# Reordering the output-projection units, spreading the w_out splits, moving the early expert-weight loads and re-placing the x1 tiles around the router tail

A Trainium2 kernel in Tile, reviewed for correctness before it was run.

## The reference

~~~python
import math
import jax, jax.numpy as jnp
from jax import lax
import numpy as np
D_MODEL = 1024
BATCH = 1
SEQ = 1024
DEPTH = 1
N_HEADS_ATTN = 8
HEAD_DIM = 64
D_ATTN = N_HEADS_ATTN * HEAD_DIM
Q_BLOCK = 128
D_SSM = D_MODEL // 2
SSM_GROUP = 16
N_SSM_GROUPS = D_SSM // SSM_GROUP
SSM_STATE = 64
DT_MIN = 1e-3
DT_MAX = 1e-1
N_EXPERT_GROUPS = 4
EXPERTS_PER_GROUP = 8
N_EXPERTS = N_EXPERT_GROUPS * EXPERTS_PER_GROUP
TOP_K = 2
D_EXPERT = D_MODEL // 4
D_IN_PROJ = 3 * D_ATTN + N_HEADS_ATTN + D_SSM + 2 * D_MODEL
EPS = 1e-6
NEG_INF = -1e30
kernel_name = "hybrid_fox_s5_hier_moe_block"
def _rmsnorm(x, g):
    xf = x.astype(jnp.float32)
    y = xf * lax.rsqrt(jnp.mean(xf * xf, axis=-1, keepdims=True) + EPS)
    return (y * g.astype(jnp.float32)).astype(x.dtype)
def _forgetting_attention(q, k, v, f_logit):
    b, s, h, d = q.shape
    n_blk = s // Q_BLOCK
    log_f = jax.nn.log_sigmoid(f_logit.astype(jnp.float32))
    cum = jnp.cumsum(log_f, axis=1).transpose(0, 2, 1)
    qf = q.astype(jnp.float32).transpose(0, 2, 1, 3) * (d ** -0.5)
    kf = k.astype(jnp.float32).transpose(0, 2, 1, 3)
    vf = v.astype(jnp.float32).transpose(0, 2, 1, 3)
    q_blk = qf.reshape(b, h, n_blk, Q_BLOCK, d).transpose(2, 0, 1, 3, 4)
    c_blk = cum.reshape(b, h, n_blk, Q_BLOCK).transpose(2, 0, 1, 3)
    pos = jnp.arange(s, dtype=jnp.int32)
    p_blk = pos.reshape(n_blk, Q_BLOCK)
    def one_block(args):
        qb, cb, pb = args
        logits = jnp.einsum('bhqd,bhkd->bhqk', qb, kf) + cb[..., :, None] - cum[:, :, None, :]
        causal = pos[None, :] <= pb[:, None]
        logits = jnp.where(causal, logits, NEG_INF)
        p = jax.nn.softmax(logits, axis=-1)
        return jnp.einsum('bhqk,bhkd->bhqd', p, vf)
    o = lax.map(one_block, (q_blk, c_blk, p_blk))
    return o.transpose(1, 0, 3, 2, 4).reshape(b, s, h, d).astype(v.dtype)
def _linear_combine(a, b):
    a1, b1 = a
    a2, b2 = b
    return a2 * a1, a2 * b1 + b2
def _s5(u, A_re, A_im, log_dt, B_re, B_im, C_re, C_im, D_skip, w_glu):
    f32 = jnp.float32
    b, s, _ = u.shape
    uf = u.astype(f32).reshape(b, s, N_SSM_GROUPS, SSM_GROUP)
    A = lax.complex(A_re.astype(f32), A_im.astype(f32))
    dt = jnp.exp(log_dt.astype(f32))[:, None]
    A_bar = jnp.exp(A * dt)
    Bm = lax.complex(B_re.astype(f32), B_im.astype(f32))
    B_bar = ((A_bar - 1.0) / A)[..., None] * Bm
    Bu = jnp.einsum('bsgc,gpc->bsgp', uf.astype(jnp.complex64), B_bar)
    A_seq = jnp.broadcast_to(A_bar, Bu.shape)
    _, state = lax.associative_scan(_linear_combine, (A_seq, Bu), axis=1)
    Cm = lax.complex(C_re.astype(f32), C_im.astype(f32))
    y = jnp.real(jnp.einsum('gcp,bsgp->bsgc', Cm, state))
    y = y + D_skip.astype(f32).reshape(N_SSM_GROUPS, SSM_GROUP) * uf
    y = jax.nn.gelu(y.reshape(b, s, D_SSM))
    y = y * jax.nn.sigmoid(y @ w_glu.astype(f32))
    return y.astype(u.dtype)
def _hier_moe(x, w_rg, b_rg, w_re, b_re, w_gate, w_up, w_down):
    f32 = jnp.float32
    b, s, d = x.shape
    t = b * s
    xt = x.reshape(t, d)
    g_prob = jax.nn.softmax((xt @ w_rg).astype(f32) + b_rg.astype(f32), axis=-1)
    g_top, g_sel = lax.top_k(g_prob, 1)
    e_logits = ((xt @ w_re).astype(f32) + b_re.astype(f32)).reshape(t, N_EXPERT_GROUPS, EXPERTS_PER_GROUP)
    idx = jnp.broadcast_to(g_sel[:, :, None], (t, 1, EXPERTS_PER_GROUP))
    e_in = jnp.take_along_axis(e_logits, idx, axis=1)[:, 0]
    e_prob = jax.nn.softmax(e_in, axis=-1)
    e_top, e_idx = lax.top_k(e_prob, TOP_K)
    w = g_top * e_top / jnp.sum(e_top, axis=-1, keepdims=True)
    expert_id = g_sel * EXPERTS_PER_GROUP + e_idx
    combine = jnp.sum(jax.nn.one_hot(expert_id, N_EXPERTS, dtype=f32) * w[..., None], axis=1).astype(x.dtype)
    y = jnp.zeros_like(xt)
    for e in range(N_EXPERTS):
        h = jax.nn.silu(xt @ w_gate[e]) * (xt @ w_up[e])
        y = y + combine[:, e:e + 1] * (h @ w_down[e])
    return y.reshape(b, s, d)
def setup_inputs(seed: int = 0) -> dict:
    key = jax.random.key(seed)
    ks = jax.random.split(key, 32)
    f32 = jnp.float32
    nrm = lambda k, shape, scale: (jax.random.normal(k, shape, f32) * scale)
    L = DEPTH
    x = jax.random.normal(ks[0], (BATCH, SEQ, D_MODEL), f32)
    norm_mix_g = 1.0 + nrm(ks[1], (L, D_MODEL), 0.02)
    w_in = nrm(ks[2], (L, D_MODEL, D_IN_PROJ), D_MODEL ** -0.5)
    b_forget = jnp.broadcast_to(jnp.linspace(1.0, 6.0, N_HEADS_ATTN, dtype=f32), (L, N_HEADS_ATTN)) + nrm(ks[3], (L, N_HEADS_ATTN), 0.1)
    q_norm_g = 1.0 + nrm(ks[4], (L, HEAD_DIM), 0.02)
    k_norm_g = 1.0 + nrm(ks[5], (L, HEAD_DIM), 0.02)
    ssm_A_re = -0.5 + nrm(ks[6], (L, N_SSM_GROUPS, SSM_STATE), 0.01)
    ssm_A_im = jnp.pi * jnp.arange(SSM_STATE, dtype=f32)[None, None, :] + nrm(ks[7], (L, N_SSM_GROUPS, SSM_STATE), 0.01)
    ssm_log_dt = jax.random.uniform(ks[8], (L, N_SSM_GROUPS), f32, math.log(DT_MIN), math.log(DT_MAX))
    ssm_B_re = nrm(ks[9], (L, N_SSM_GROUPS, SSM_STATE, SSM_GROUP), (2 * SSM_GROUP) ** -0.5)
    ssm_B_im = nrm(ks[10], (L, N_SSM_GROUPS, SSM_STATE, SSM_GROUP), (2 * SSM_GROUP) ** -0.5)
    ssm_C_re = nrm(ks[11], (L, N_SSM_GROUPS, SSM_GROUP, SSM_STATE), (2 * SSM_STATE) ** -0.5)
    ssm_C_im = nrm(ks[12], (L, N_SSM_GROUPS, SSM_GROUP, SSM_STATE), (2 * SSM_STATE) ** -0.5)
    ssm_D = nrm(ks[13], (L, D_SSM), 1.0)
    w_glu = nrm(ks[14], (L, D_SSM, D_SSM), D_SSM ** -0.5)
    w_proj_attn = nrm(ks[15], (L, D_ATTN, D_MODEL), D_ATTN ** -0.5)
    w_proj_ssm = nrm(ks[16], (L, D_SSM, D_MODEL), D_SSM ** -0.5)
    w_out = nrm(ks[17], (L, D_MODEL, D_MODEL), D_MODEL ** -0.5)
    norm_ffn_g = 1.0 + nrm(ks[18], (L, D_MODEL), 0.02)
    w_router_group = nrm(ks[19], (L, D_MODEL, N_EXPERT_GROUPS), D_MODEL ** -0.5)
    b_router_group = nrm(ks[20], (L, N_EXPERT_GROUPS), 0.01)
    w_router_expert = nrm(ks[21], (L, D_MODEL, N_EXPERTS), D_MODEL ** -0.5)
    b_router_expert = nrm(ks[22], (L, N_EXPERTS), 0.01)
    w_expert_gate = nrm(ks[23], (L, N_EXPERTS, D_MODEL, D_EXPERT), D_MODEL ** -0.5)
    w_expert_up = nrm(ks[24], (L, N_EXPERTS, D_MODEL, D_EXPERT), D_MODEL ** -0.5)
    w_expert_down = nrm(ks[25], (L, N_EXPERTS, D_EXPERT, D_MODEL), D_EXPERT ** -0.5)
    return {"x": x, "norm_mix_g": norm_mix_g, "w_in": w_in, "b_forget": b_forget,
            "q_norm_g": q_norm_g, "k_norm_g": k_norm_g,
            "ssm_A_re": ssm_A_re, "ssm_A_im": ssm_A_im, "ssm_log_dt": ssm_log_dt,
            "ssm_B_re": ssm_B_re, "ssm_B_im": ssm_B_im, "ssm_C_re": ssm_C_re, "ssm_C_im": ssm_C_im,
            "ssm_D": ssm_D, "w_glu": w_glu, "w_proj_attn": w_proj_attn, "w_proj_ssm": w_proj_ssm,
            "w_out": w_out, "norm_ffn_g": norm_ffn_g,
            "w_router_group": w_router_group, "b_router_group": b_router_group,
            "w_router_expert": w_router_expert, "b_router_expert": b_router_expert,
            "w_expert_gate": w_expert_gate, "w_expert_up": w_expert_up, "w_expert_down": w_expert_down}
def reference(x, norm_mix_g, w_in, b_forget, q_norm_g, k_norm_g,
              ssm_A_re, ssm_A_im, ssm_log_dt, ssm_B_re, ssm_B_im, ssm_C_re, ssm_C_im,
              ssm_D, w_glu, w_proj_attn, w_proj_ssm, w_out, norm_ffn_g,
              w_router_group, b_router_group, w_router_expert, b_router_expert,
              w_expert_gate, w_expert_up, w_expert_down):
    b, s, _ = x.shape
    splits = np.cumsum([D_ATTN, D_ATTN, D_ATTN, N_HEADS_ATTN, D_SSM, D_MODEL]).tolist()
    for l in range(DEPTH):
        h = _rmsnorm(x, norm_mix_g[l])
        z = h @ w_in[l]
        q, k, v, f, u_ssm, g_attn, g_ssm = jnp.split(z, splits, axis=-1)
        q = _rmsnorm(q.reshape(b, s, N_HEADS_ATTN, HEAD_DIM), q_norm_g[l])
        k = _rmsnorm(k.reshape(b, s, N_HEADS_ATTN, HEAD_DIM), k_norm_g[l])
        v = v.reshape(b, s, N_HEADS_ATTN, HEAD_DIM)
        y_attn = _forgetting_attention(q, k, v, f + b_forget[l]).reshape(b, s, D_ATTN)
        y_ssm = _s5(u_ssm, ssm_A_re[l], ssm_A_im[l], ssm_log_dt[l], ssm_B_re[l], ssm_B_im[l],
                    ssm_C_re[l], ssm_C_im[l], ssm_D[l], w_glu[l])
        mixed = (jax.nn.sigmoid(g_attn) * (y_attn @ w_proj_attn[l])
                 + jax.nn.sigmoid(g_ssm) * (y_ssm @ w_proj_ssm[l]))
        x = x + mixed @ w_out[l]
        x = x + _hier_moe(_rmsnorm(x, norm_ffn_g[l]), w_router_group[l], b_router_group[l],
                          w_router_expert[l], b_router_expert[l],
                          w_expert_gate[l], w_expert_up[l], w_expert_down[l])
    return x
_drawn_inputs = setup_inputs
def setup_inputs(seed=0):
    import zlib
    import numpy as np
    out = dict(_drawn_inputs(seed))
    spreads = {}
    factors = {'norm_mix_g': 3.413,
     'q_norm_g': 5.862,
     'k_norm_g': 5.147,
     'ssm_A_re': 64.0,
     'ssm_B_im': 3.099,
     'ssm_C_re': 2.802,
     'ssm_C_im': 3.007,
     'b_router_group': 26.952,
     'b_router_expert': 20.531,
     'norm_ffn_g': 4.53}
    for name, (base, spread) in spreads.items():
        noise = np.random.default_rng([zlib.crc32(name.encode()), seed]).standard_normal(out[name].shape)
        drawn = base * np.exp(spread * noise) if base else spread * noise
        out[name] = __import__('jax').numpy.asarray(drawn.astype(out[name].dtype))
    for name, factor in factors.items():
        out[name] = (out[name] * factor).astype(out[name].dtype)
    return out
~~~

## The kernel before

This version passed the check below.

Parts that the change does not touch are left out, as marked.

~~~python
import itertools
import math
from contextlib import ExitStack
import concourse.bass as bass
import concourse.tile as tile
from concourse import mybir
from concourse.masks import make_identity
from concourse._compat import with_exitstack
F32 = mybir.dt.float32
F32R = mybir.dt.float32r
BF16 = mybir.dt.bfloat16
I32 = mybir.dt.int32
U32 = mybir.dt.uint32
AF = mybir.ActivationFunctionType
ALU = mybir.AluOpType
AX = mybir.AxisListType
P = 128
D = 1024
S = 1024
NT = S // P
KD = D // P
H = 8
DH = 64
G = 32
CG = 16
EPS = 1e-6
NEG = -1e30
MAGIC = 12582912.0
TWO_PI = 2.0 * math.pi
GB = 8
NE = 32
CAP = 96
SLOTS = 26
SLOTS2 = 9
SLOTSR = 9
NBLK = (S + CAP - 1) // CAP
@with_exitstack
def hybrid_block(ctx: ExitStack, tc: tile.TileContext, t, out):
    nc = tc.nc
    def pool(stack, name, bufs=1, side=None, space=None):
# ... lines 41 to 45 left out
        return stack.enter_context(tc.tile_pool(name=name, bufs=bufs, **kw))
    PSUM = bass.MemoryType.PSUM
# ... lines 48 to 50 left out
    def mmtile():
        return psA.tile([P, 512], F32, tag="A", name="psA_t")
    def smtile():
        return psB.tile([P, 512], F32, tag="B", name="psB_t")
# ... lines 55 to 57 left out
    def slot(name, shape=(S,), dt=F32, where=None):
        pl, n = where or (slab, SLOTS)
        return pl.tile([P] + list(shape), dt, tag="s4", name=name, bufs=n)
# ... lines 61 to 73 left out
    x_stack = ctx.enter_context(ExitStack())
    xp = pool(x_stack, "xp", 1, side="right")
    w_in3 = t["w_in"].rearrange("(k p) f -> p k f", p=P)
    def gate_load(g):
        raws = []
        for kh in range(2):
            raw = wu.tile([P, 2, 520], F32, name="raw_u", bufs=4).rearrange("p a b -> p (a b)")[:, 0:S].rearrange(
                "p (k f) -> p k f", k=4) if g < 2 else slot("raw_g", (4, 256))
            nc.sync.dma_start(raw, w_in3[:, 4 * kh:4 * kh + 4, 2056 + g * 256:2056 + g * 256 + 256])
            raws.append(raw)
        return raws
    def x_load(i):
        x_ = xp.tile([P, D], F32, name="x" if i < 4 else "x2", tag="x" if i < 4 else "uS", bufs=4)
        nc.sync.dma_start(x_, t["x"][i * P:(i + 1) * P, :])
        return x_
    gmix = cp.tile([P, KD], F32, name="gmix")
# ... lines 90 to 92 left out
    for k in range(0, KD, 2):
        raw_u.append(wu.tile([P, 2, 520], F32, name="raw_u", bufs=4))
        nc.sync.dma_start(raw_u[-1], w_in3[:, k:k + 2, 1536:2056])
    xs2 = [x_load(i) for i in range(4, NT)]
    dt = tp.tile([P, G], F32, name="dt")
    nc.sync.dma_start(dt, t["ssm_log_dt"].partition_broadcast(P))
    ap2 = tp.tile([G, 2, 2, 64], F32, name="ap2")
# ... lines 100 to 102 left out
    ident = cp.tile([P, P], F32, name="ident")
    make_identity(nc, ident)
    identb = cp.tile([P, P], BF16, name="identb")
    nc.vector.tensor_copy(identb, ident)
    mhalf = cp.tile([P, 4], F32, name="mhalf")
# ... lines 108 to 120 left out
    def gate_products(m, w, n):
# ... lines 122 to 129 left out
        ge = gev.tile([P, 512], F32, name="ge")
# ... lines 131 to 135 left out
    FL = fp.tile([64, S], F32, name="FL")
    FL, Fa = FL[0:H], FL[32:32 + H]
    halves = [slice(0, 512), slice(512, S)]
    def normalize(xs):
        for x_ in xs:
            junk = xp.tile([P, D], F32, name="junk")
            ss = xp.tile([P, 1], F32, name="ss", bufs=4)
            nc.scalar.activation(junk, x_, AF.Square, accum_out=ss)
            nc.vector.tensor_scalar(ss, ss, 1.0 / D, EPS, op0=ALU.mult, op1=ALU.add)
            rstd = xp.tile([P, 1], F32, name="rstd", bufs=4)
# ... lines 146 to 148 left out
    def turn_x(xs, k, hs):
        ps = smtile()
        for r in range(4):
            nc.tensor.transpose(ps[:, r * P:(r + 1) * P], xs[r][:, k * P:(k + 1) * P], ident)
# ... lines 153 to 171 left out
    def store_u(pu, pf, half):
        hs = halves[half]
        for m in range(4):
            dst = uS[m].rearrange("p t j -> p j t")[:, half * 64:half * 64 + 64, :]
            src = pu[m].rearrange("p (j t) -> p j t", t=8)
            if m % 2:
                nc.vector.tensor_copy(dst, src)
            else:
                nc.scalar.copy(dst, src)
        nc.scalar.copy(Fa[:, hs], pf[32:32 + H, :])
# ... lines 182 to 190 left out
    with tc.issue_after(power.ins):
        tri = cp.tile([P, P], F32, name="tri")
# ... lines 193 to 195 left out
        mask_s = cp.tile([P, 256], BF16, name="mask_s")
# ... lines 197 to 199 left out
        mask_m = cp.tile([P, P], BF16, name="mask_m")
# ... lines 201 to 203 left out
        bfor = cp.tile([H, 1], F32, name="bfor")
        nc.gpsimd.dma_start(bfor, t["b_forget"].rearrange("(p o) -> p o", o=1))
        gk2 = cp.tile([P, 1], F32, name="gk2")
        gqt = cp.tile([P, 1], F32, name="gqt")
# ... lines 208 to 210 left out
    xs = xs2
    pu, pf = [mmtile() for _ in range(4)], smtile()
    with tc.issue_after(first_half.ins), tc.issue_after(first_act.ins):
        normalize(xs)
# ... lines 215 to 217 left out
    def exp_acc(dst, src, shape, name):
        xc = tp.tile(shape, F32, name=name + "_x")
        n = tp.tile(shape, F32, name=name + "_n")
        q = tp.tile(shape, F32, name=name + "_q")
        s = tp.tile(shape, I32, name=name + "_s")
        nc.vector.tensor_scalar(xc, src, -87.0, 88.0, op0=ALU.max, op1=ALU.min)
        nc.vector.tensor_scalar(n, xc, 1.0 / math.log(2.0), MAGIC, op0=ALU.mult, op1=ALU.add)
        nc.vector.tensor_scalar(n, n, -MAGIC, None, op0=ALU.add)
# ... lines 226 to 237 left out
    Are = tp.tile([P, G], F32, name="Are")
    Aim = tp.tile([P, G], F32, name="Aim")
    ps = smtile()
    for a, dst in ((0, Are), (1, Aim)):
        nc.tensor.transpose(ps[:, a * G:(a + 1) * G],
                            ap2[:, a].rearrange("g o p -> g (o p)"), ident[0:G, 0:G])
        nc.vector.tensor_copy(dst, ps[:, a * G:(a + 1) * G])
    E = tp.tile([P, 9, G], F32, name="E")
    nc.vector.memset(E[:, 0, :], 1.0)
    rd = tp.tile([P, G], F32, name="rd")
# ... lines 248 to 251 left out
    ph = tp.tile([P, G], F32, name="ph")
    nc.vector.tensor_tensor(ph, Aim, dt, ALU.mult)
    nc.vector.tensor_scalar(ph, ph, 1.0 / TWO_PI, None, op0=ALU.mult)
    wt = tp.tile([P, G], F32, name="wt")
    wrap(ph, wt)
    nc.vector.tensor_scalar(ph, ph, -1.0, None, op0=ALU.mult)
    phh = sp.tile([P, G], F32, name="phh")
    phl = sp.tile([P, G], F32, name="phl")
# ... lines 260 to 263 left out
    qt = sp.tile([P, 1], F32, name="qt")
    nc.vector.memset(qt[0:64], 0.0)
    nc.vector.memset(qt[64:128], 0.25)
    sgn = sp.tile([P, 1], F32, name="sgn")
    nc.vector.memset(sgn[0:64], TWO_PI)
    nc.vector.memset(sgn[64:128], -TWO_PI)
    sg = sp.tile([P, 1], F32, name="sg")
    nc.vector.memset(sg[0:64], 1.0)
    nc.vector.memset(sg[64:128], -1.0)
    tn = tp.tile([P, 9, G], F32, name="tn")
    t2 = tp.tile([P, 9, G], F32, name="t2")
    t3 = tp.tile([P, 9, G], F32, name="t3")
# ... lines 276 to 280 left out
    U1 = tp.tile([P, 9, G], F32, name="U1")
    U2 = tp.tile([P, 9, G], F32, name="U2")
# ... lines 283 to 290 left out
    Cre = sp.tile([P, G, CG], F32, name="Cre")
    Cim = sp.tile([P, G, CG], F32, name="Cim")
    for nm, dst in (("ssm_C_re", Cre), ("ssm_C_im", Cim)):
        cin = tp.tile([P, 4, 2, 64], F32, name="cin", bufs=2)
        src = t[nm].rearrange("(b a) c p -> (a c) b p", a=8)
        nc.sync.dma_start(cin[:, :, 0, :], src)
        nc.sync.dma_start(cin[:, :, 1, :], src)
        ps = smtile()
        for b in range(4):
            nc.tensor.transpose(ps[:, b * P:(b + 1) * P],
                                cin[:, b].rearrange("q o p -> q (o p)"), ident)
        nc.scalar.copy(dst.rearrange("p g c -> p (g c)"), ps)
    Bre = tp.tile([P, G, CG], F32, name="Bre")
    Bim = tp.tile([P, G, CG], F32, name="Bim")
# ... lines 305 to 307 left out
    Dd = tp.tile([CG, G], F32, name="Dd")
    nc.sync.dma_start(Dd, t["ssm_D"].rearrange("(g c) -> c g", c=CG))
    D16 = sp.tile([CG, G, CG], F32, name="D16")
    nc.vector.tensor_tensor(D16, Dd.unsqueeze(2).to_broadcast([CG, G, CG]),
                            ident[0:CG, 0:CG].unsqueeze(1).to_broadcast([CG, G, CG]), ALU.mult)
    sc = [tp.tile([P, G], F32, name=f"sc{a}") for a in range(6)]
# ... lines 314 to 331 left out
    Bbr = sp.tile([P, G, CG], F32, name="Bbr")
    Bbi = sp.tile([P, G, CG], F32, name="Bbi")
    bt = tp.tile([P, G, CG], F32, name="bt")
# ... lines 335 to 342 left out
    Bst = sp.tile([P, G, CG], F32, name="Bst")
    nc.vector.tensor_copy(Bst[0:64], Bbr[0:64])
    nc.vector.tensor_copy(Bst[64:128], Bbi[64:128])
    U1r = sp.tile([P, G, 8], F32, name="U1r")
    U2r = sp.tile([P, G, 8], F32, name="U2r")
    U1g = sp.tile([P, G, 9], F32, name="U1g")
    U2g = sp.tile([P, G, 9], F32, name="U2g")
# ... lines 350 to 353 left out
    E8 = sp.tile([P, G], F32, name="E8")
    nc.vector.tensor_copy(E8, E[:, 8, :])
    j8 = sp.tile([P, P], F32, name="j8")
# ... lines 357 to 361 left out
    uS.extend(xp.tile([P, 8, P], F32, name="uS", tag="uS", bufs=4) for m in range(4))
    store_u(pu, pf, 0)
    pu, pf = [mmtile() for _ in range(4)], smtile()
    raw_gs = [gate_load(g) for g in range(2)]
    gates = {}
    def gate_run(m):
        g = m // 2
        if m % 2 == 0:
            if g + 1 not in gates and g + 1 < 8:
                gates[g + 1] = gate_split(raw_gs[g + 1])
            if g + 2 < 8:
# ... lines 373 to 387 left out
    def forget_sums():
        fl, fa = FL, Fa
        nc.vector.scalar_tensor_tensor(fa, fl, -1.0, fl, op0=ALU.mult, op1=ALU.max)
        nc.scalar.activation(fa, fa, AF.Exp, scale=-1.0)
        nc.scalar.activation(fa, fa, AF.Ln, bias=1.0)
        nc.vector.scalar_tensor_tensor(fl, fl, 0.0, fa, op0=ALU.min, op1=ALU.subtract)
        ones = fs.tile([H, S], F32, name="Fo")
        nc.gpsimd.memset(ones, 1.0)
        nc.gpsimd.dma_start(negF_d[:, 2, :], ones)
        nc.gpsimd.dma_start(negF_d[:, 3, :], ones)
        fm = fs.tile([H, S], F32, name="Fm")
# ... lines 399 to 404 left out
        negFh = fs.tile([H, S], F32R, name="Fh")
# ... lines 406 to 411 left out
    with ExitStack() as st:
# ... lines 413 to 415 left out
        Yg = up.tile([P, 8, 512], F32, name="Yg")
        wp2 = st.enter_context(tc.tile_pool(name="ssm_w", bufs=1, side="right", reuse_waits="tile"))
        uTs = []
        def load_u(b):
            uT = wp2.tile([P, GB, P], F32, name="uT", bufs=3)
# ... lines 421 to 428 left out
        for b in range(G // GB):
# ... lines 430 to 432 left out
            v = wp2.tile([P, GB, P], F32, name="v", tag="t1")
            w = wp2.tile([P, GB, P], F32, name="w", tag="t2")
            CO = wp2.tile([P, GB, P], F32, name="CO")
            SI = wp2.tile([P, GB, P], F32, name="SI")
# ... lines 437 to 446 left out
            HQ = wp2.tile([P, GB, 9, CG], F32, name="HQ")
            PT = wp2.tile([P, GB, 8, CG], F32, name="PT", tag="t4")
            tq = wp2.tile([P, GB, 9, CG], F32, name="tq", tag="t3")
# ... lines 450 to 458 left out
            Mt = wp2.tile([P, GB, P], F32, name="Mt")
            nc.gpsimd.memset(Mt, 0.0)
            Ka = wp2.tile([CG, GB, P], F32, name="Ka")
            for q4 in range(GB // 4):
                ps = smtile()
                for r in range(4):
                    g = q4 * 4 + r
# ... lines 466 to 474 left out
            def turn(dst, src, sl, op):
                zt = wp2.tile([P, 4, P], F32, name="zt", bufs=2)
# ... lines 477 to 481 left out
            zin = wp2.tile([P, GB, P], F32, name="zin")
            uT = uTs[b]
            for q4 in range(GB // 4):
                sl = slice(q4 * 4, q4 * 4 + 4)
                psp = smtile()
                for r in range(4):
                    g = q4 * 4 + r
# ... lines 489 to 491 left out
                Pm = wp2.tile([P, 4, P], F32, name="Pm")
                nc.scalar.copy(Pm, v4(psp))
                px = smtile()
                for r in range(4):
                    nc.tensor.matmul(px[:, r * P:(r + 1) * P], Pm[:, r, :], uT[:, q4 * 4 + r, :],
                                     start=True, stop=True)
                turn(zin[:, sl, :], v4(px), sl, ALU.subtract)
            rho = wp2.tile([P, GB, P], F32, name="rho", tag="t4")
            nc.vector.tensor_copy(rho, E8[:, gs].unsqueeze(2).to_broadcast([P, GB, P]))
            nc.vector.memset(rho[:, :, 0:1], 0.0)
            zc = wp2.tile([P, GB, P], F32, name="zc", tag="t2")
            nc.gpsimd.memset(zc[:, :, 0:1], 0.0)
            for q4 in range(GB // 4):
                sl = slice(q4 * 4, q4 * 4 + 4)
                rs = smtile()
                nc.vector.tensor_tensor_scan(rs, rho[:, sl].rearrange("p g j -> p (g j)"),
                                             zin[:, sl].rearrange("p g j -> p (g j)"),
                                             0.0, op0=ALU.mult, op1=ALU.add)
                turn(zc[:, sl, 1:P], v4(rs)[:, :, 0:P - 1], sl, ALU.add)
                ps = smtile()
                for r in range(4):
                    g = q4 * 4 + r
# ... lines 514 to 526 left out
    with ExitStack() as st:
# ... lines 528 to 536 left out
        yT = gp.tile([P, 4, S], F32, name="yT")
        yTh = gp.tile([P, 4, S], F32R, name="yTh")
        yTl = gp.tile([P, 4, S], F32R, name="yTl")
        for k in range(4):
            for half in range(2):
                ps = smtile()
                for r in range(4):
                    nc.tensor.transpose(ps[:, r * P:(r + 1) * P],
# ... lines 545 to 550 left out
        for m in range(4):
            ms = slice(m * P, m * P + P)
            for n in range(2):
                ns = slice(n * 512, n * 512 + 512)
                ps = smtile()
                for k in range(4):
                    wh, wl = [w_[:, k % 2, ms] for w_ in wgl_[k // 2]]
# ... lines 558 to 560 left out
                sgl = gp.tile([P, 512], F32, name="sgl", bufs=2)
                nc.scalar.activation(sgl, ps, AF.Sigmoid)
                yo = gp.tile([P, 512], F32, name="yo", bufs=2)
# ... lines 564 to 568 left out
    for m in range(12, 16):
        gate_run(m)
    def split_slot(nm, src, cols=slice(0, S), dst=None, where=None):
        raw = slot("yr" + nm, where=where)
        nc.sync.dma_start(raw[:, cols], src)
        yh, yl = dst or (slot("yh" + nm, dt=F32R, where=where), slot("yl" + nm, dt=F32R, where=where))
        nc.scalar.copy(yh[:, cols], raw[:, cols])
        nc.vector.tensor_tensor(yl[:, cols], raw[:, cols], f32(yh[:, cols]), ALU.subtract)
        return yh, yl
    def mixed_weights(a, mg):
        w3 = t["w_proj_attn" if a == 0 else "w_proj_ssm"].rearrange("(k p) f -> p k f", p=P)
        raw = slot("raw_m", (4, 256))
        nc.sync.dma_start(raw, w3[:, :, mg * P:mg * P + 256])
# ... lines 582 to 592 left out
    def mixed_group(ys, mg, wg, emit, grp, pss, by_tokens=False):
        ws, gts = wg
        for n, j in [(n, j) for n in range(2) for j in range(2)] if by_tokens else [(n, j) for j in range(2) for n in range(2)]:
            ns = slice(n * 512, n * 512 + 512)
            ps = pss[2 * j + n] if pss else mmtile()
            for k in grp:
                yh, yl = ys[k]
# ... lines 600 to 611 left out
    def mixed_ssm():
# ... lines 613 to 623 left out
        for mg in range(0, KD, 2):
            wg = wg if mg == 0 else mixed_weights(1, mg)
            yield from mixed_group(ys, mg, wg, emit, (0, 1, 2, 3), None)
    gev_stack.close()
    st = ctx.enter_context(ExitStack())
    ap_ = pool(st, "att", 1, side="right")
    sel = ap_.tile([P, 2, P], F32R, name="sel")
# ... lines 631 to 633 left out
    def run_all(*gens):
        live = [[g, n, lo, hi, 0] for g, n, lo, hi in gens]
        while live:
            x = min(live, key=lambda v: v[2] + (v[4] + 0.5) / v[1] * (v[3] - v[2]))
            try:
                next(x[0])
# ... lines 640 to 644 left out
    def proj_weights(pr):
        parts = []
        for k2 in range(0, KD, 2):
            wh = wq.tile([P, 2, 384], F32R, name="wqh", bufs=5)
            wl = wq.tile([P, 2, 384], F32R, name="wql", bufs=5)
            raw = wq.tile([P, 2, 3, P], F32, name="raw_q", bufs=2)
# ... lines 651 to 658 left out
    def new_pair(pr):
# ... lines 660 to 662 left out
        p_.V = ap_.tile([P, NT, 2, 2, 64], F32R, name="V", bufs=2)
# ... lines 664 to 671 left out
    def proj(p_, half):
        qk = slot("qk", (4, 256))
        ss = ap_.tile([P, 4, 4], F32, name="ss", bufs=2)
        rstd = ap_.tile([P, 4, 4], F32, name="rstd", bufs=2)
# ... lines 676 to 701 left out
    def prep(p_, half):
        qk = p_.qk
        ns = slice(half * 512, half * 512 + 512)
        pk = smtile()
        for r in range(4):
            nc.tensor.transpose(pk[:, r * P:(r + 1) * P], qk[:, r, 128:256], ident)
        pq = smtile()
        for r in range(4):
            nc.tensor.transpose(pq[:, r * P:(r + 1) * P], qk[:, r, 0:128], ident)
        yield
        for a in range(2):
            rows = slice(a * 64, a * 64 + 64)
            kx, ky = p_.KX[a], p_.KY[a]
            qx = ap_.tile([P, 512], F32R, tag="QX", name="QX", bufs=4)
            qy = ap_.tile([P, 512], F32R, tag="QY", name="QY", bufs=4)
# ... lines 717 to 726 left out
        for a in range(2):
            kx, qx = p_.KX[a], p_.QX[a, half]
            mx = ap_.tile([P, 2, 4], F32, name="mx", bufs=2)
            for r in range(4):
                i = half * 4 + r
                qs = slice(r * P, r * P + P)
                for c in range(half + 1):
                    valid = min(512, (i + 1) * P - c * 512)
                    n = max(256, valid)
                    ps = smtile()
                    diag = (c == half)
                    nc.tensor.matmul(ps[:, :n], qx[0:66, qs], kx[0:66, c * 512:c * 512 + n],
                                     start=True, stop=not diag)
                    if diag:
                        nc.tensor.matmul(ps[:, valid - P:valid], identb, mask_m,
                                         start=False, stop=True)
                    nc.vector.tensor_reduce(mx[:, c, r:r + 1], ps[:, :valid], axis=AX.X, op=ALU.max)
                yield
            if half:
                nc.vector.tensor_tensor(mx[:, 0, :], mx[:, 0, :], mx[:, 1, :], ALU.max)
            ps = smtile()
            nc.tensor.transpose(ps[0:4, 0:P], mx[:, 0, :], ident)
            mh = ap_.tile([4, P], F32R, name="mh", bufs=2)
            ml = ap_.tile([4, P], F32R, name="ml", bufs=2)
# ... lines 751 to 755 left out
    def attend(p_, c, last=None):
        nkt = 4 * c + 4
        yu = ap_.tile([P, 512], F32, name="yu", bufs=1)
        sums = []
        for a in range(2):
            kx, qx, ky, qy = p_.KX[a], p_.QX[a, c], p_.KY[a], p_.QY[a, c]
            acc = psA.tile([P, 512], F32, tag="A", name="acc")
            sm = ap_.tile([P, 512], F32, name="sm", bufs=2)
# ... lines 764 to 769 left out
            for kt in range(nkt):
                ks = slice(kt * P, kt * P + P)
                o0 = max(0, kt * P - c * 512)
                diag = kt >= 4 * c
                if 512 - o0 < 256:
                    o0 -= P
                    d0, dn = 0, 256
                else:
                    d0, dn = 128, 128
                n = 512 - o0
                ps = smtile()
                nc.tensor.matmul(ps[:, :n], ky[:, ks], qy[:, o0:], start=True, stop=False)
                if diag:
                    nc.tensor.matmul(ps[:, 0:dn], identb, mask_s[:, d0:d0 + dn], start=False, stop=False)
                nc.tensor.matmul(ps[:, :n], kx[0:68, ks], qx[0:68, o0:], start=False, stop=True)
                pH = ap_.tile([P, 512], F32R, name="pH", bufs=4)
                pL = ap_.tile([P, 512], F32R, tag="pL", name="pL", bufs=4)
                nc.scalar.activation(pH[:, :n], ps[:, :n], AF.Exp)
                pe = ap_.tile([P, 512], F32, name="pe", bufs=3) if kt else sm
# ... lines 789 to 792 left out
                late.append((kt, o0, n, pH, pL))
                if len(late) > 3:
                    values(*late.pop(0))
                yield
# ... lines 797 to 801 left out
            sh = ap_.tile([P, 512], F32R, name="sh", bufs=1)
            nc.scalar.copy(sh, sm)
            sl = ap_.tile([P, 512], F32R, tag="pL", name="sl", bufs=4)
            nc.vector.tensor_tensor(sl, sm, f32(sh), ALU.subtract)
            sums += [(a, sh), (a, sl)]
            yield
        ps = smtile() if last is not None else mmtile()
        for j, (a, v) in enumerate(sums):
            nc.tensor.matmul(ps, sel[:, a], v, start=(j == 0), stop=(j == 3))
# ... lines 811 to 824 left out
    for pr in range(4):
        if pr < 3:
            nxt = new_pair(pr + 1)
            run_all((attend(cur, 0), 10, 0.1, 1), (proj(nxt, 0), 12, 0, 1), (prep(cur, 1), 10, 0.25, 1))
            if pr < 2:
                run_all((attend(cur, 1), 18, 0.1, 1), (proj(nxt, 1), 12, 0, 1), (prep(nxt, 0), 10, 0.3, 1))
            else:
                fill = mixed_ssm()
                run_all((attend(cur, 1), 18, 0.1, 1), (proj(nxt, 1), 12, 0, 0.9), (prep(nxt, 0), 10, 0.3, 1),
                        (itertools.islice(fill, 5), 5, 0.9, 1.1))
            cur = nxt
        else:
            wq_stack.close()
            slab2 = pool(ctx, "slab2")
            S2 = (slab2, SLOTS2)
            y3 = []
            ya, wgs = [], []
            def ready_a():
                for k in range(3):
                    ya.append(split_slot("a", yaT_d[k * P:(k + 1) * P, :], where=S2))
                    yield
                for mg in (0, 2):
# ... lines 847 to 853 left out
    SR = (slabR, SLOTSR)
    S1 = (slab, SLOTS)
    mxw = [SR] * 4 + [S2] + [SR] * 3
    mxh, mxl = {}, {}
    def emit_a(m, ns, ps, gt):
# ... lines 859 to 861 left out
        for q in range(2):
            v = m // 4, 2 * n + q
            if m % 4 == 0:
                mxh[v] = slot("mxh", (4, 256), F32R)
                mxl[v] = slot("mxl", (4, 256), F32R, where=mxw.pop(0))
            mh, ml = mxh[v][:, m % 4], mxl[v][:, m % 4]
            gq = gt[:, q * 256:q * 256 + 256]
            nc.scalar.copy(mh, gq)
            nc.vector.tensor_tensor(ml, gq, f32(mh), ALU.subtract)
    def go(gen):
        for _ in gen:
            pass
    pss = [[mmtile() for _ in range(4)], [smtile() for _ in range(4)]]
    for q in range(2):
        go(mixed_group(ya, 2 * q, wgs[q], emit_a, (0, 1, 2), pss[q]))
    ya.append(split_slot("a", yaT_d[384:512, 0:512], slice(0, 512), y3.pop()))
    wo3 = t["w_out"].rearrange("(k p) f -> p k f", p=P)
    wos, wos_raw = {}, {}
    def out_loads(n):
        for c in range(len(wos_raw), len(wos_raw) + n):
            h, k2 = c // 4, c % 4
            raw = slot("raw_o", (2, 512), where=S2)
            tc.keep_in_program_order(nc.sync.dma_start(raw, wo3[:, 2 * k2:2 * k2 + 2, h * 512:h * 512 + 512]))
            wos_raw[h, k2] = raw
    def out_splits(n):
        for c in range(len(wos), len(wos) + n):
            raw = wos_raw[c // 4, c % 4]
            wh, wl = slot("woh", (2, 512), F32R), slot("wol", (2, 512), F32R)
            nc.scalar.copy(wh, raw)
            nc.vector.tensor_tensor(wl, raw, f32(wh), ALU.subtract)
            wos[c // 4, c % 4] = wh, wl
    def out_weights(n):
        out_loads(n)
        out_splits(n)
    wg = mixed_weights(0, 4)
    for q in range(2):
        go(mixed_group(ya, 2 * q, wgs[q], emit_a, (3,), pss[q]))
        if q == 0:
            wgn = mixed_weights(0, 6)
            out_weights(2)
    go(mixed_group(ya, 4, wg, emit_a, (0, 1, 2, 3), [mmtile() for _ in range(4)]))
    out_weights(3)
    go(mixed_group(ya, 6, wgn, emit_a, (0, 1, 2, 3), None, True))
    out_loads(3)
    rp = pool(ctx, "rout")
    gid = rp.tile([P, 4, 8], F32, name="gid")
    nc.gpsimd.iota(gid, pattern=[[1, 4], [0, 8]], base=0, channel_multiplier=0,
                   allow_small_or_imprecise_dtypes=True)
    gid = gid.rearrange("p a b -> p (a b)")
    trib = rp.tile([P, P], BF16, name="trib")
    nc.vector.tensor_copy(trib, tri)
    oneb = rp.tile([P, P], BF16, name="oneb")
    nc.vector.memset(oneb, 1.0)
    run = rp.tile([P, NE], BF16, name="run")
    nc.vector.memset(run, 0.0)
    iocap = rp.tile([P, CAP], F32, name="iocap")
    nc.gpsimd.iota(iocap, pattern=[[1, CAP]], base=0, channel_multiplier=0,
                   allow_small_or_imprecise_dtypes=True)
    place = rp.tile([P, 2], F32, name="place")
# ... lines 921 to 924 left out
    spot = rp.tile([P, NT, 2], I32, name="spot")
    ent = rp.tile([P, NT, 2, 2], F32, name="ent")
    for a in range(2):
        nc.gpsimd.iota(ent[:, :, a, 0:1], pattern=[[P, NT], [0, 1]], base=0, channel_multiplier=1,
                       allow_small_or_imprecise_dtypes=True)
    xn_d = tc.dram_tile([S, D], F32, name="xn_d")
    tbl_d = tc.dram_tile([NE * CAP * NBLK, 2], F32, name="tbl_d")
    def load_expert(e, raws, wd):
        if isinstance(e, int):
            sel = lambda ap: ap[e]
        else:
            sel = lambda ap: ap[bass.ds(e, 1)].rearrange("o a b -> (o a) b")
        wd3 = sel(t["w_expert_down"]).rearrange("(p j) f -> p j f", j=2)
# ... lines 938 to 980 left out
    ORDER = [(o % 4) * 8 + o // 4 for o in range(NE)]
    def place_of(nm, shape, tiles, c, where):
        def get():
            if c not in tiles:
                tiles[c] = slot(nm, shape, where=where)
            return tiles[c]
        return get
    RAW = [[S2] * 4, [S2] * 4, [S1] * 4, [S1] * 4, [S1, S1, SR, SR]]
    SET = [o % 5 for o in range(NE)]
    WD = [[S1] * 2, [SR] * 2, [SR] * 2, [S1] * 2, [S2, SR]]
    raw_t, wd_t, ws_t = {}, {}, {}
    ahead = [load_expert(ORDER[o], [place_of("raw_e", (4, 256), raw_t, (SET[o], q), RAW[SET[o]][q]) for q in range(4)],
                         [place_of("wd", (S,), wd_t, (o % 5, j), WD[o % 5][j]) for j in range(2)]) for o in range(NE)]
    got = []
    AHEAD = {0: [(0, 6)], 2: [(1, 6)], 8: [(2, 4)], 12: [(3, 6), (4, 2)], 14: [(4, 2)]}
    ix = rp.tile([CAP, NE], I32, name="ix")
    wts = rp.tile([CAP, NE], F32, name="wts")
    empty = rp.tile([P, NE], F32, name="empty")
    cnt = rp.tile([P, NE], F32, name="cnt")
    XG = []
    def rows_tile(where):
        XG.append(slot("XG", where=where) if where is SR else where.tile([P, S], F32, name="XG"))
        nc.gpsimd.memset(XG[-1], 0.0)
    ptab = mmtile()
    with ExitStack() as st:
        xp = pool(st, "x1p", 1, side="right")
        gfB = xp.tile([P, D], F32, name="gfB")
        nc.sync.dma_start(gfB, t["norm_ffn_g"].partition_broadcast(P))
        wrt = xp.tile([P, KD, 40], F32, name="wrt")
        nc.vector.memset(wrt[:, :, 4:8], 0.0)
        nc.sync.dma_start(wrt[:, :, 0:4], t["w_router_group"].rearrange("(k p) f -> p k f", p=P))
        nc.sync.dma_start(wrt[:, :, 8:40], t["w_router_expert"].rearrange("(k p) f -> p k f", p=P))
        gcol = xp.tile([P, KD], F32, name="gcol")
        nc.sync.dma_start(gcol, t["norm_ffn_g"].rearrange("(k p) -> p k", p=P))
        nc.vector.tensor_tensor(wrt, wrt, gcol.unsqueeze(2).to_broadcast([P, KD, 40]), ALU.mult)
        rbias = xp.tile([P, 40], F32, name="rbias")
        nc.vector.memset(rbias[:, 4:8], NEG)
        nc.sync.dma_start(rbias[:, 0:4], t["b_router_group"].partition_broadcast(P))
        nc.sync.dma_start(rbias[:, 8:40], t["b_router_expert"].partition_broadcast(P))
        x1s = {}
        def product(i, n):
            if i not in x1s:
                x1s[i] = slot("x1", where=(SR, S2)[i - NT + 2]) if i >= NT - 2 else xp.tile([P, D], F32, name="x1", bufs=2)
                nc.gpsimd.dma_start(x1s[i], t["x"][i * P:(i + 1) * P, :])
            x1 = x1s[i]
            ns = slice(n * 512, n * 512 + 512)
            ps = mmtile()
            for k in range(KD):
                if k == KD // 2:
                    yield
                mh, ml = [v[k // 4, i // 2][:, k % 4, i % 2 * P:i % 2 * P + P] for v in (mxh, mxl)]
                wh, wl = [v[:, k % 2, :] for v in wos[n, k // 2]]
                nc.tensor.matmul(ps, mh, wh, start=(k == 0), stop=False)
                nc.tensor.matmul(ps, mh, wl, start=False, stop=False)
                nc.tensor.matmul(ps, ml, wh, start=False, stop=(k == KD - 1))
            nc.vector.tensor_tensor(x1[:, ns], ps, x1[:, ns], ALU.add)
        def tail(i):
            order = [n for j, n in units if j == i]
            x1 = x1s[i]
            ts_ = slice(i * P, (i + 1) * P)
            junk = xp.tile([P, 512], F32, name="junk1", bufs=1)
            ss = xp.tile([P, 2], F32, name="ss1", bufs=5)
            apart = i >= NT // 2
            for h in range(2):
                if apart or h == 0:
                    pl = smtile()[:, 0:40]
                n = order[h]
                ps = smtile()
                for r in range(4):
                    k = n * 4 + r
                    nc.tensor.transpose(ps[:, r * P:(r + 1) * P], x1[:, k * P:(k + 1) * P], ident)
                xT = xp.tile([P, 4, P], F32, name="xT1", bufs=2)
                xf = xT.rearrange("p a b -> p (a b)")
                nc.scalar.copy(xf[:, 0:256], ps[:, 0:256])
                nc.vector.tensor_copy(xf[:, 256:512], ps[:, 256:512])
                nc.scalar.activation(junk, x1[:, n * 512:n * 512 + 512], AF.Square, accum_out=ss[:, h:h + 1])
                for r in range(4):
                    k = n * 4 + r
                    nc.tensor.matmul(pl, xT[:, r, :], wrt[:, k, :], start=((apart or h == 0) and r == 0),
                                     stop=((apart or h == 1) and r == 3))
                if h == 0:
                    if apart:
                        first = xp.tile([P, 40], F32, name="first", bufs=4)
                        nc.vector.tensor_copy(first, pl)
                    yield
            if apart:
                nc.vector.tensor_tensor(first, pl, first, ALU.add)
                pl = first
            nc.gpsimd.dma_start(out[ts_, :], x1)
            rstd = xp.tile([P, 1], F32, name="rstd1", bufs=2)
            nc.vector.tensor_tensor(rstd, ss[:, 0:1], ss[:, 1:2], ALU.add)
            nc.vector.tensor_scalar(rstd, rstd, 1.0 / D, EPS, op0=ALU.mult, op1=ALU.add)
            nc.gpsimd.tensor_tensor(rstd, rstd, mhalf[:, 0:1], ALU.pow)
            sm = lambda nm, n=1, dt_=F32: xp.tile([P, n], dt_, name=nm, bufs=2)
            lg = sm("lg", 40)
            nc.vector.scalar_tensor_tensor(lg, pl, rstd, rbias, op0=ALU.mult, op1=ALU.add)
            g8 = lg[:, 0:8]
            gm = sm("gm", 8)
            nc.vector.max(gm, g8)
            gi = xp.tile([P, 8], U32, name="gi")
            nc.vector.max_index(gi, gm, g8)
# ... lines 1082 to 1088 left out
            le = xp.tile([P, 32], F32, name="le")
            nc.vector.tensor_scalar(le, gid, gf, NEG, op0=ALU.not_equal, op1=ALU.mult)
            nc.vector.tensor_tensor(le, le, lg[:, 8:40], ALU.add)
            em = sm("em", 8)
            nc.vector.max(em, le)
            ei = xp.tile([P, 8], U32, name="ei")
            nc.vector.max_index(ei, em, le)
# ... lines 1096 to 1102 left out
            tes = [xp.tile([P, 2, NE], F32, name="te", bufs=4) for a in range(2)]
            for a in range(2):
                nc.vector.tensor_scalar(tes[a][:, 0, :], oh[a], ent[:, i, a, 0:1], None, op0=ALU.mult)
            yield
            pp = smtile()
            nc.tensor.matmul(pp[:, 0:32], trib, mb, start=True, stop=False)
            nc.tensor.matmul(pp[:, 0:32], oneb, run, start=False, stop=True)
# ... lines 1110 to 1118 left out
            jk = xp.tile([P, 32], F32, name="jk")
            for a in range(2):
# ... lines 1121 to 1124 left out
                at = xp.tile([P, CAP], F32, name="at", bufs=2)
                nc.vector.tensor_scalar(at, iocap, pos[:, a:a + 1], None, op0=ALU.is_equal)
                nc.tensor.matmul(ptab[0:CAP, 0:2 * NE], at, te.rearrange("p f e -> p (f e)"),
                                 start=(i == 0 and a == 0), stop=(i == NT - 1 and a == 1))
            nc.vector.scalar_tensor_tensor(spot[:, i, :], pos, float(NE), ef, op0=ALU.mult, op1=ALU.add)
            xn = xp.tile([P, D], F32, name="xn1", bufs=1)
            if i < NT - 1:
                nc.vector.scalar_tensor_tensor(xn, x1, rstd, gfB, op0=ALU.mult, op1=ALU.mult)
                nc.gpsimd.dma_start(xn_d[ts_, :], xn)
            else:
                a, b = slice(0, 512), slice(512, D)
                nc.vector.scalar_tensor_tensor(xn[:, a], x1[:, a], rstd, gfB[:, a], op0=ALU.mult, op1=ALU.mult)
                nc.scalar.activation(xn[:, b], x1[:, b], AF.Copy, scale=rstd)
                nc.gpsimd.tensor_tensor(xn[:, b], xn[:, b], gfB[:, b], ALU.mult)
                nc.sync.dma_start(xn_d[ts_, a], xn[:, a])
                ends["store"] = nc.sync.dma_start(xn_d[ts_, b], xn[:, b])
        ends = {}
        units = [(0, 0), (1, 0), (0, 1), (1, 1), (2, 0), (2, 1), (3, 0), (3, 1)] + [(i, n) for n in (1, 0) for i in range(4, NT)]
        tails = {}
        def behind_products(u):
            if 0 < u <= len(units):
                i = units[u - 1][0]
                next(tails.setdefault(i, tail(i)))
            if u > 1 and units[u - 2] in done:
                next(tails[units[u - 2][0]], None)
        done = [u for o, u in enumerate(units) if u[0] in [v[0] for v in units[:o]]]
        for u, (i, n) in enumerate(units):
            for o, m in AHEAD.get(u, ()):
                for _ in range(m):
                    r_ = next(ahead[o])
                got[o:] = [r_]
            if u == 8:
                rows_tile(SR)
                rows_tile(SR)
            pr = product(i, n)
            next(pr)
            if u == 1:
                out_splits(3)
            behind_products(u)
            for _ in pr:
                pass
        behind_products(len(units))
        behind_products(len(units) + 1)
        for _ in range(2):
            next(ahead[2])
        for _ in range(2):
            r_ = next(ahead[4])
        pc = smtile()
        nc.tensor.matmul(pc[:, 0:NE], oneb, run, start=True, stop=True)
        nc.vector.tensor_scalar(empty, pc[:, 0:NE], place[:, 0:1], place[:, 1:2], op0=ALU.is_le, op1=ALU.mult)
# ... lines 1175 to 1183 left out
    def turn_rows(xg):
        xh = mt.tile([P, KD, CAP], F32R, name="xh")
        xl = mt.tile([P, KD, CAP], F32R, name="xl")
        for kk in range(2):
            ps = smtile()
            for r in range(4):
                pe = nc.tensor.transpose(ps[:, r * CAP:(r + 1) * CAP], xg[0:CAP, kk * 4 + r::8], ident[0:CAP, 0:CAP])
# ... lines 1191 to 1205 left out
    def hidden(ps):
        si = mt.tile([CAP, 256], F32, name="si", bufs=1)
        nc.scalar.activation(si, ps[:, 0:256], AF.Silu)
        hh = mt.tile([CAP, 256], F32, name="hh", bufs=1)
        dve = nc.vector.tensor_tensor(hh, ps[:, 256:512], si, ALU.mult)
        yield dve
        ph = smtile()
        for j in range(2):
            nc.tensor.transpose(ph[:, j * CAP:(j + 1) * CAP], hh[:, j::2], ident[0:CAP, 0:CAP])
        hT = mt.tile([P, 2, CAP], F32, name="hT2")
        act = nc.scalar.copy(hT.rearrange("p a b -> p (a b)"), ph[:, 0:2 * CAP])
        yield hT, act
    def down(hT, wd, ix, wcol, apart=()):
        R = mt.tile([CAP, D], F32, name="R")
# ... lines 1220 to 1225 left out
        sc = nc.gpsimd.indirect_dma_start(out=out[:, :],
                                          out_offset=bass.IndirectOffsetOnAxis(ap=ix, axis=0),
                                          in_=R, in_offset=None, bounds_check=S - 1, oob_is_err=False,
                                          compute_op=ALU.add)
        for other in apart:
            tc.declare_no_dep(sc.ins, other.ins, reason="disjoint rows")
        return act, sc, pe
# ... lines 1233 to 1239 left out
    tick = em_.tile([P, 1], F32, name="tick")
# ... lines 1241 to 1267 left out
    for o in range(NE):
# ... lines 1269 to 1283 left out
        if behind:
            with after(pe):
                _, sc, pe = down(*behind, apart=scs[-3:])
            scs.append(sc)
            load(o + 4, 2)
# ... lines 1289 to 1296 left out
        w_now = w_next
    down(*behind, apart=scs[-3:])
    nblk = em_.tile([1, 2], F32, name="nblk")
    nc.vector.tensor_reduce(nblk[:, 0:1], cnt[0:1, :], axis=AX.X, op=ALU.max)
    nc.vector.tensor_scalar(nblk[:, 0:1], nblk[:, 0:1], 1.0 / CAP, 0.5 - 0.5 / CAP, op0=ALU.mult, op1=ALU.add)
    nc.vector.tensor_scalar(nblk[:, 1:2], nblk[:, 0:1], MAGIC, -MAGIC, op0=ALU.add, op1=ALU.add)
    cnti = em_.tile([1, NE + 1], I32, name="cnti")
# ... lines 1304 to 1307 left out
    with tc.If(nb > 1):
# ... lines 1309 to 1311 left out
        nc.gpsimd.dma_start(tbl_d.rearrange("(b p e) f -> p b (e f)", p=CAP, e=NE),
                            pad[0:CAP].rearrange("p e f -> p (e f)").unsqueeze(1).to_broadcast([CAP, NBLK, 2 * NE]))
        for i in range(NT):
            for a in range(2):
                nc.gpsimd.indirect_dma_start(
                    out=tbl_d[:, :], out_offset=bass.IndirectOffsetOnAxis(ap=spot[:, i, a:a + 1], axis=0),
                    in_=ent[:, i, a, :], in_offset=None)
        with tc.For_i(1, nb, 1) as b:
            with tc.For_i(0, NE, 1) as e:
                ne = nc.values_load(cnti[0:1, bass.ds(e, 1)], min_val=0, max_val=S)
                with tc.If(ne > b * CAP):
                    td = em_.tile([CAP, 2], F32, name="td")
                    nc.sync.dma_start(td, tb4[bass.ds(b, 1), :, bass.ds(e, 1), :].rearrange("b p e f -> (b p) (e f)"))
                    dx = em_.tile([CAP, 1], I32, name="dx")
# ... lines 1326 to 1334 left out
_INS = ["x", "norm_mix_g", "w_in", "b_forget", "q_norm_g", "k_norm_g",
# ... lines 1336 to 1339 left out
def kernel(**inputs):
# ... lines 1341 to 1345 left out
    for name in _INS:
        a = _np.ascontiguousarray(inputs[name])
        arrays[f"in_{name}"] = a
        args[name] = nc.dram_tensor(f"in_{name}", a.shape, mybir.dt.from_np(a.dtype),
                                    kind="ExternalInput").ap()[0]
    out = nc.dram_tensor("out_rows", (S, D), F32, kind="ExternalOutput").ap()
# ... lines 1352 to 1356 left out
~~~

## The change

The output projection now runs all four column-half-0 units of tokens 0–3 before their half-1 units. The last four `w_out` pieces can then be split one per unit instead of in a burst. Expert 1's early load is divided into four gate/up pieces at unit 4 and two down pieces at unit 11. This frees two right-slab slots for the `x1` tiles of token blocks 2 and 3. Every router tail now evacuates its first partial logits to SBUF, as the later blocks already did.

~~~diff
--- before.py
+++ after.py
@@ -899,9 +899,10 @@
         if q == 0:
             wgn = mixed_weights(0, 6)
             out_weights(2)
     go(mixed_group(ya, 4, wg, emit_a, (0, 1, 2, 3), [mmtile() for _ in range(4)]))
-    out_weights(3)
+    out_weights(2)
+    out_loads(1)
     go(mixed_group(ya, 6, wgn, emit_a, (0, 1, 2, 3), None, True))
     out_loads(3)
     rp = pool(ctx, "rout")
     gid = rp.tile([P, 4, 8], F32, name="gid")
@@ -991,9 +992,9 @@
     raw_t, wd_t, ws_t = {}, {}, {}
     ahead = [load_expert(ORDER[o], [place_of("raw_e", (4, 256), raw_t, (SET[o], q), RAW[SET[o]][q]) for q in range(4)],
                          [place_of("wd", (S,), wd_t, (o % 5, j), WD[o % 5][j]) for j in range(2)]) for o in range(NE)]
     got = []
-    AHEAD = {0: [(0, 6)], 2: [(1, 6)], 8: [(2, 4)], 12: [(3, 6), (4, 2)], 14: [(4, 2)]}
+    AHEAD = {0: [(0, 6)], 4: [(1, 4)], 8: [(2, 4)], 11: [(1, 2)], 12: [(3, 6), (4, 2)], 14: [(4, 2)]}
     ix = rp.tile([CAP, NE], I32, name="ix")
     wts = rp.tile([CAP, NE], F32, name="wts")
     empty = rp.tile([P, NE], F32, name="empty")
     cnt = rp.tile([P, NE], F32, name="cnt")
@@ -1019,9 +1020,9 @@
         nc.sync.dma_start(rbias[:, 8:40], t["b_router_expert"].partition_broadcast(P))
         x1s = {}
         def product(i, n):
             if i not in x1s:
-                x1s[i] = slot("x1", where=(SR, S2)[i - NT + 2]) if i >= NT - 2 else xp.tile([P, D], F32, name="x1", bufs=2)
+                x1s[i] = slot("x1", where=S2 if i == NT - 1 else SR) if i in (2, 3, NT - 2, NT - 1) else xp.tile([P, D], F32, name="x1", bufs=2)
                 nc.gpsimd.dma_start(x1s[i], t["x"][i * P:(i + 1) * P, :])
             x1 = x1s[i]
             ns = slice(n * 512, n * 512 + 512)
             ps = mmtile()
@@ -1039,12 +1040,10 @@
             x1 = x1s[i]
             ts_ = slice(i * P, (i + 1) * P)
             junk = xp.tile([P, 512], F32, name="junk1", bufs=1)
             ss = xp.tile([P, 2], F32, name="ss1", bufs=5)
-            apart = i >= NT // 2
             for h in range(2):
-                if apart or h == 0:
-                    pl = smtile()[:, 0:40]
+                pl = smtile()[:, 0:40]
                 n = order[h]
                 ps = smtile()
                 for r in range(4):
                     k = n * 4 + r
@@ -1055,18 +1054,15 @@
                 nc.vector.tensor_copy(xf[:, 256:512], ps[:, 256:512])
                 nc.scalar.activation(junk, x1[:, n * 512:n * 512 + 512], AF.Square, accum_out=ss[:, h:h + 1])
                 for r in range(4):
                     k = n * 4 + r
-                    nc.tensor.matmul(pl, xT[:, r, :], wrt[:, k, :], start=((apart or h == 0) and r == 0),
-                                     stop=((apart or h == 1) and r == 3))
+                    nc.tensor.matmul(pl, xT[:, r, :], wrt[:, k, :], start=(r == 0), stop=(r == 3))
                 if h == 0:
-                    if apart:
-                        first = xp.tile([P, 40], F32, name="first", bufs=4)
-                        nc.vector.tensor_copy(first, pl)
+                    first = xp.tile([P, 40], F32, name="first", bufs=4)
+                    nc.vector.tensor_copy(first, pl)
                     yield
-            if apart:
-                nc.vector.tensor_tensor(first, pl, first, ALU.add)
-                pl = first
+            nc.vector.tensor_tensor(first, pl, first, ALU.add)
+            pl = first
             nc.gpsimd.dma_start(out[ts_, :], x1)
             rstd = xp.tile([P, 1], F32, name="rstd1", bufs=2)
             nc.vector.tensor_tensor(rstd, ss[:, 0:1], ss[:, 1:2], ALU.add)
             nc.vector.tensor_scalar(rstd, rstd, 1.0 / D, EPS, op0=ALU.mult, op1=ALU.add)
@@ -1138,13 +1134,13 @@
                 nc.gpsimd.tensor_tensor(xn[:, b], xn[:, b], gfB[:, b], ALU.mult)
                 nc.sync.dma_start(xn_d[ts_, a], xn[:, a])
                 ends["store"] = nc.sync.dma_start(xn_d[ts_, b], xn[:, b])
         ends = {}
-        units = [(0, 0), (1, 0), (0, 1), (1, 1), (2, 0), (2, 1), (3, 0), (3, 1)] + [(i, n) for n in (1, 0) for i in range(4, NT)]
+        units = [(i, n) for n in range(2) for i in range(4)] + [(i, n) for n in (1, 0) for i in range(4, NT)]
         tails = {}
         def behind_products(u):
-            if 0 < u <= len(units):
-                i = units[u - 1][0]
+            for v in ([], [0], [1, 2])[u - 1] if 0 < u < 4 else [u - 1][:max(0, min(u, len(units) + 1 - u))]:
+                i = units[v][0]
                 next(tails.setdefault(i, tail(i)))
             if u > 1 and units[u - 2] in done:
                 next(tails[units[u - 2][0]], None)
         done = [u for o, u in enumerate(units) if u[0] in [v[0] for v in units[:o]]]
@@ -1157,10 +1153,10 @@
                 rows_tile(SR)
                 rows_tile(SR)
             pr = product(i, n)
             next(pr)
-            if u == 1:
-                out_splits(3)
+            if u < 4:
+                out_splits(1)
             behind_products(u)
             for _ in pr:
                 pass
         behind_products(len(units))
~~~

## The check

The check is the build for the chip, then a run in the instruction-level simulator with its race detector on. The run must end, and the outputs must be finite and agree with the reference within bounds. The ways it can end:

A. it passes
B. a data race: two accesses to the same memory (SBUF, PSUM or DRAM) that nothing orders, a PSUM bank conflict among them
C. a semaphore race: a wait that different increments can meet, or an increment or clear that is not ordered with a wait and can change what the wait sees
D. deadlock or hang: instructions wait on each other for ever, whether the build finds the cycle, the simulator stops, or the run times out
E. NaN or inf turns up in an output or on the way
F. wrong values: finite, but they differ from the reference by more than the check allows
G. a read of memory that was never written or still holds another tile's data, or an access out of bounds
H. the build refuses the kernel: no space, an operand or instruction that the hardware rules do not allow, or a check of the builder such as low-precision accumulation
I. the chip stops the program with an error

## The review, before the run

**Unit order and tails.** The new `units` are (0..3, 0), (0..3, 1), (4..7, 1), (4..7, 0).
- The new `for v in …` selects nothing at u=0 and u=1, unit 0 at u=2, units 1 and 2 at u=3, and `[u-1]` from u=4 to 16. At u=17 the slice is empty.
- Each unit is advanced once, after its product is complete.
- `done` holds units 4–7 and 12–15, so third stages run in block order 0..7. The `ptab` start/stop flags and the `run` order hold.

**w_out pieces.** Pieces 0–3 are split before the loop, and 4–7 at u=0..3 by `out_splits(1)`. The first use of `wos[1, *]` is unit 4. Safe.

**slab2, 9 slots.**
- At u=0: `mxl` (1,0), raw_o 4–7 and four expert-0 raws make exactly 9.
- At u=4 raw_o 4–7 have been split, so 1+4+4 = 9.
- `mxl` (1,0) is last read at unit 5, so `x1s[7]` at unit 11 fits.
- Raw 4 held across `mixed_group(ya, 6, …)` needs one slot, one of the two that raws 2 and 3 leave.

**slabR, 9 slots.**
- Seven `mxl` plus `x1s[2]` and `x1s[3]` make 9.
- Before `rows_tile` at u=8, three `mxl` are finished (i=0..3). The two rows and `x1s[6]` take them.
- `x1s[2]` ends at u=8 and `x1s[3]` at u=9, so expert 1's two `wd` tiles fit at u=11.
- The raws of expert 4 at u=14 use the `mxl` of i=4,5.

**slab, 26 slots.** 16 split weights + 8 `mxh` + 2 `wd` = 26. Four `mxh` are free by u=8 for expert 2, and eight split weights after unit 11 for the eight tiles at u=12. No slot cycle found.

**Rotating tiles.** `first` has 4 buffers: blocks 0–3 hold all four, and block 0's is read for the last time at u=5, before block 4 asks at u=9. `ss` has 5. `rstd1`, `te` and the small tiles overlap by two blocks, as they already did for blocks 4–7.

**PSUM.** Each half's `pl` is its own `smtile()`, with `start=(r == 0), stop=(r == 3)`. By the Trainium skill's PSUM page, a starting matmul clears written-bits over its whole bank in the quadrants it writes. Here no other open group shares that bank. Adding the halves in fp32 on VectorE changes only rounding.

**Least trusted: `got`.** The bookkeeping is `got[o:] = [r_]`. This is a slice assignment: it drops every entry from `o` to the end, and appends if `o` is past the end. It behaves like `got[o] = r_` only while `o` never decreases. The old `AHEAD` visited 0, 1, 2, 3, 4, 4. The new one visits 0, 1, 2, **1**, 3, 4, 4:

- u=8: `got` = [r0, r1, r2]
- u=11, o=1: `got[1:]` → [r0, r1], and r2 is lost
- u=12, o=3: past the end → [r0, r1, r3]
- u=12, o=4: → [r0, r1, r3, r4]
- u=14, o=4: → [r0, r1, r3, r4, r4]

The length is again 5, so later loads from expert 5 on would land at the right index and nothing would raise. Positions 2 and 3 now name the loads of positions 3 and 4. After the loop, `next(ahead[2])` discards its result, so nothing visible repairs entry 2.

The consumer is in left-out lines. A list addressed by expert position most plausibly supplies the raw and down tiles for each trip of `for o in range(NE)`. In that case two experts (`ORDER[2]` = 16, `ORDER[3]` = 24) run with another expert's weights. Those tiles are written and tracked, so neither the race detector nor the uninitialised-read check would object. The values stay finite. With `norm_ffn_g` scaled by 4.53 the expert outputs are large, and every token routed to either expert would be off well beyond rounding.

The change passes only if `got` does not select tiles.

Chances: A 0.24, B 0.02, C 0.01, D 0.05, E 0.01, F 0.61, G 0.02, H 0.03, I 0.01.

Forecast: F

## The result

The version gave wrong values.

~~~text
output 0 (1, 1024, 1024): relative error 2.949e-01 (under 2e-2 is asked for); farthest at (0, 183, 962): 51.961387634277344 for -22.490222930908203
~~~

## The repair

A later version passed the same check. Against the failing version:

~~~diff
--- before.py
+++ after.py
@@ -1142,19 +1142,19 @@
                 i = units[v][0]
                 next(tails.setdefault(i, tail(i)))
             if u > 1 and units[u - 2] in done:
                 next(tails[units[u - 2][0]], None)
         done = [u for o, u in enumerate(units) if u[0] in [v[0] for v in units[:o]]]
         for u, (i, n) in enumerate(units):
             for o, m in AHEAD.get(u, ()):
                 for _ in range(m):
                     r_ = next(ahead[o])
-                got[o:] = [r_]
+                got[o:o + 1] = [r_]
             if u == 8:
                 rows_tile(SR)
                 rows_tile(SR)
             pr = product(i, n)
             next(pr)
             if u < 4:
                 out_splits(1)
             behind_products(u)
             for _ in pr:
~~~

## Why

**The fault.** The line is `got[o:] = [r_]`, in the loop over `units`. The line that exposes it is the new `AHEAD` table. The slice `got[o:]` reaches to the end of the list, so the assignment replaces entry `o` and also deletes every entry behind it. When `o` is past the end, it appends.

**Before the change.** `AHEAD` visits positions in the order 0, 1, 2, 3, 4, 4, which never goes down. Entry `o` is then always the last entry or a new one, so nothing is lost. The list ends as [r0, r1, r2, r3, r4].

**After the change.** Position 1 is visited at u=4 and again at u=11, with position 2 between them at u=8:

- u=0, `(0, 6)`: [r0]
- u=4, `(1, 4)`: [r0, r1]
- u=8, `(2, 4)`: [r0, r1, r2]
- u=11, `(1, 2)`: `got[1:]` removes r1 and r2 and leaves [r0, r1]
- u=12, `(3, 6)`: position 3 is past the end of two entries, giving [r0, r1, r3]
- u=12, `(4, 2)`: past the end of three, giving [r0, r1, r3, r4]
- u=14, `(4, 2)`: past the end of four, giving [r0, r1, r3, r4, r4]

The list has five entries, as it should, so its length gives no sign. Positions 2 and 3 hold the loads of positions 3 and 4. By `ORDER`, positions 2, 3 and 4 are experts 16, 24 and 1.

If the expert loop takes tiles from `got` by position, the tokens of expert 16 run through the weights of expert 24, and those of expert 24 through the weights of expert 1. These are real, written, tracked tiles with finite contents. That agrees with the first failure being a comparison: relative error 2.949e-01 where 2e-2 is allowed.

**The repair.** One line differs: `got[o:o + 1] = [r_]`. The slice covers at most one entry, so at u=11 only entry 1 is replaced and r2 stays. Positions 3 and 4 then append in turn, and the second visit to 4 replaces itself. The list is [r0, r1, r2, r3, r4] again.

This is a cure. It puts each load back at its own position and leaves the check alone. It still relies on first visits coming in the order 0, 1, 2, … without a gap, because a skipped position would be closed up by appending.

**What has nothing to do with it.** The passing version keeps the new order of `units`, the selection in `behind_products`, `out_splits(1)` for u < 4, the split into `out_weights(2)` and `out_loads(1)`, the new places of `x1s`, and the separate `pl` and `first` for every block. The new `AHEAD` table also stays. It is legal once the bookkeeping accepts a return to an earlier position.

**Not settled.** The lines that read `got` are left out, so the exact pairing of experts and weights in the loop is an inference from the list. Nothing shows how token row 183 was routed, so the farthest element is not tied to either expert. No run isolates the two experts.

## On a chip

Yes, the chip would give the same kind of wrong output. The list is handled in Python while the program is built, so the instructions themselves would name the wrong weight tiles, with no error raised. This rests on the code shown, the inference that the expert loop takes its tiles from `got`, and the one-line repair; no chip run is shown.

## The review in hindsight

The forecast F was right, and it named the line the repair changes. The deciding step was to write out `got` after each `AHEAD` entry, reading `got[o:] = [r_]` as a slice assignment and comparing the orders 0, 1, 2, 3, 4, 4 and 0, 1, 2, **1**, 3, 4, 4. Noticing that the list comes back to five entries explained why nothing would raise. The slot and PSUM counts found no fault, and the passing version keeps all of those lines.

One sentence claimed too much: "every token routed to either expert would be off". `ix` and `wts` are shaped `[CAP, NE]`, so the main expert loop handles at most 96 tokens per expert. Tokens beyond that go to the loop under `with tc.If(nb > 1):`, and no shown line has that loop read `got`. The forecast did not depend on this.

## What to carry to other kernels

When a change splits or reorders staged loads, check the Python bookkeeping of their handles as well as the slots. A slice assignment such as `got[o:] = [r_]` works as an indexed store only while `o` never decreases and skips no position, and a single return to an earlier position drops the later entries. Write the list out after every step and compare each entry: a correct length proves nothing, and a wrong but valid tile can pass the race and uninitialised-read checks and show only against the reference.
